# A change to a kernel

A Trainium2 kernel in raw Bass. Each change is traced through the code before it is run; then its result is given, and at the end why.

## The inputs

From the reference program:

~~~python
D_MODEL = 2048
BATCH = 1
SEQ = 256
DEPTH = 1
DEC_BATCH = 8
DEC_SEQ = 8
PAST_LEN = 2048
PAGE_SIZE = 128
MIX_WIDTH = D_MODEL // 2
RWKV_HEAD_DIM = 64
RWKV_HEADS = MIX_WIDTH // RWKV_HEAD_DIM
DECAY_RANK = 64
AAA_RANK = 64
GATE_RANK = 128
SGU_CHUNK = 128
SGU_GROUPS = 8
SGU_GROUP_DIM = MIX_WIDTH // SGU_GROUPS
XATTN_HEADS = 4
XATTN_HEAD_DIM = MIX_WIDTH // XATTN_HEADS
MEM_LEN = 256
N_BRANCH = 3
D_FF = 11 * D_MODEL // 4
CONV_WIDTH = 3
RMS_EPS = 1e-6
LN_EPS = 1e-5
GN_EPS = 64e-5
N_SHIFT = 3 * MIX_WIDTH + DECAY_RANK + AAA_RANK + GATE_RANK
N_IN = N_SHIFT + 2 * MIX_WIDTH + MIX_WIDTH + N_BRANCH * D_MODEL
kernel_name = 'rwkv7_sgu_memxattn_gated_hybrid_step'
_drawn_inputs = setup_inputs
def setup_inputs(seed: int = 0) -> dict:
    key = jax.random.key(seed)
    ks = iter(jax.random.split(key, 48))
    f32 = jnp.float32
    L, D, W, F2 = DEPTH, D_MODEL, MIX_WIDTH, 2 * D_FF
    nrm = lambda shape, s: jax.random.normal(next(ks), shape, f32) * s
    gain = lambda shape: 1.0 + nrm(shape, 0.05)
    return {
        'x_prompt': nrm((BATCH, SEQ, D), 1.0),
        'x_sample': nrm((DEC_BATCH, DEC_SEQ, D), 1.0),
        'mem_prompt': nrm((BATCH, MEM_LEN, D), 1.0),
        'state_wkv': nrm((L, DEC_BATCH, RWKV_HEADS, RWKV_HEAD_DIM, RWKV_HEAD_DIM), 0.3),
        'state_shift': nrm((L, DEC_BATCH, N_SHIFT), 1.0),
        'cache_mem_k': nrm((L, DEC_BATCH, MEM_LEN, XATTN_HEADS, XATTN_HEAD_DIM), 1.0),
        'cache_mem_v': nrm((L, DEC_BATCH, MEM_LEN, XATTN_HEADS, XATTN_HEAD_DIM), 1.0),
        'state_ffn_conv': nrm((L, DEC_BATCH, CONV_WIDTH - 1, F2), 1.0),
        'g_pre_mix': gain((L, D)),
        'w_in': nrm((L, D, N_IN), D ** -0.5),
        'mu_shift': jax.random.uniform(next(ks), (L, N_SHIFT), f32),
        'w0': jax.random.uniform(next(ks), (L, W), f32, -5.0, -0.5),
        'w_decay': nrm((L, DECAY_RANK, W), DECAY_RANK ** -0.5),
        'a0': nrm((L, W), 0.5),
        'w_aaa': nrm((L, AAA_RANK, W), AAA_RANK ** -0.5),
        'w_gate': nrm((L, GATE_RANK, W), GATE_RANK ** -0.5),
        'k_k': 0.85 + nrm((L, W), 0.05),
        'k_a': gain((L, W)),
        'r_k': nrm((L, RWKV_HEADS, RWKV_HEAD_DIM), 0.1),
        'lnx_w': gain((L, W)),
        'lnx_b': nrm((L, W), 0.02),
        'sgu_g': gain((L, W)),
        'sgu_b': nrm((L, W), 0.02),
        'w_s': nrm((L, SGU_GROUPS, SGU_CHUNK, SGU_CHUNK), SGU_CHUNK ** -0.5),
        'b_s': 1.0 + nrm((L, SGU_GROUPS, SGU_CHUNK), 0.1),
        'g_mem': gain((L, D)),
        'w_mem_k': nrm((L, D, W), D ** -0.5),
        'w_mem_v': nrm((L, D, W), D ** -0.5),
        'w_branch': nrm((L, N_BRANCH, W, D), W ** -0.5),
        'w_out': nrm((L, D, D), D ** -0.5),
        'g_post_mix': gain((L, D)),
        'g_pre_ffn': gain((L, D)),
        'w_up': nrm((L, D, F2), D ** -0.5),
        'conv_w': nrm((L, CONV_WIDTH, F2), CONV_WIDTH ** -0.5),
        'conv_b': nrm((L, F2), 0.02),
        'w_down': nrm((L, D_FF, D), D_FF ** -0.5),
        'g_post_ffn': gain((L, D)),
    }
def setup_inputs(seed=0):
    import zlib
    import numpy as np
    out = dict(_drawn_inputs(seed))
    spreads = {}
    factors = {'lnx_b': 6.371, 'sgu_b': 2.835, 'conv_b': 3.433}
    for name, (base, spread) in spreads.items():
        noise = np.random.default_rng([zlib.crc32(name.encode()), seed]).standard_normal(out[name].shape)
        drawn = base * np.exp(spread * noise) if base else spread * noise
        out[name] = __import__('jax').numpy.asarray(drawn.astype(out[name].dtype))
    for name, factor in factors.items():
        out[name] = (out[name] * factor).astype(out[name].dtype)
    return out
~~~

## The kernel

This version passes the check below. Parts that the changes do not touch are left out, as marked.

~~~python
from contextlib import ExitStack, contextmanager
import concourse.bass as bass
from concourse import mybir
F32 = mybir.dt.float32
F32R = mybir.dt.float32r
ALU = mybir.AluOpType
ACT = mybir.ActivationFunctionType
AX_X = mybir.AxisListType.X
ds = bass.ds
P = 128
D = 2048
KD = D // P
TP, NB, TB = 256, 8, 8
TS = NB * TB
T = TP + TS
W = D // 2
# ... lines 17 to 19 left out
NSH = 3 * W + 64 + 64 + 128
KSH = NSH // P
# ... lines 22 to 31 left out
EXT = TP + 1 + NB * (TB + 1)
# ... lines 33 to 36 left out
U_MEM, U_GUQ, U_RW = 0, 16, 40
U_BR = [66, 90, 114]
U_OUT, U_FFN, U_END = 138, 154, 286
T_MEM, T_GUQ, T_RW = 0, 8, 32
# ... lines 41 to 48 left out
for _name, _n in PARAMS:
# ... lines 50 to 52 left out
class Prog:
# ... lines 54 to 59 left out
    def do(self, ins, name=None):
        name = name or self.own
        ins.then_inc(self.sem(name), 1)
        self.n[name] = self.n.get(name, 0) + 1
        self.eng.wait_ge(self.sem(name), self.value(name))
    @contextmanager
    def loop(self, start, end, per):
        with self.eng.Fori(start, end) as i:
# ... lines 68 to 71 left out
            before = dict(self.n)
# ... lines 73 to 78 left out
def hybrid_step(nc, A, O):
    ctx = ExitStack()
    with ctx:
        sems = {}
        def S(name):
            if name not in sems:
                sems[name] = ctx.enter_context(nc.semaphore(name))
            return sems[name]
        def sb(name, shape, dt=F32):
            return ctx.enter_context(nc.sbuf_tensor(name, shape, dt))
        raw = [sb(f"raw{i}", [P, 2048]) for i in range(2)]
        hi = [sb(f"hi{i}", [P, 2048], F32R) for i in range(NS)]
        lo = [sb(f"lo{i}", [P, 2048], F32R) for i in range(NS)]
        ah = sb("ah", [P, KD, T], F32R)
        al_ = sb("al", [P, KD, T], F32R)
# ... lines 94 to 100 stand in the diff
        wk = sb("work", [P, 5120])
        zz = sb("small", [P, 1664])
        prm = sb("prm", [P, NPRM])
        ident = sb("ident", [P, P])
        ones = sb("ones", [P, P])
        blk = sb("head_ones", [P, P])
# ... lines 107 to 113 left out
        bank = [ctx.enter_context(nc.psum_tensor(f"bank{i}", [P, 512], F32)) for i in range(8)]
        mixf = mix[:, :, :].rearrange("p k t -> p (k t)")
# ... lines 116 to 123 left out
        def pcol(name, j, n=1):
            c = COL[name] + j
            return prm[:, c:c + n] if isinstance(c, int) else prm[:, ds(c, n)]
# ... lines 127 to 140 left out
        def load_unit(sp, src, c, k=0, i=0):
            if c >= 2 or k:
                count = lin(c - 1, k, i)
                if k:
                    count = sp.to_reg(count)
                    sp.wait_ge(S("hi_done"), 1)
                sp.wait_ge(S("hi_done"), count)
                sp.wait_ge(S("lo_done"), count)
            sp.dma_start(raw[c % 2][:, :].rearrange("p (k n) -> p k n", n=src.shape[2]), src)\
              .then_inc(S(f"raw_loaded{c % 2}"), 16)
# ... lines 151 to 153 left out
        def hi_unit(act, c, k=0, i=0, pk=None):
            if c >= U_END:
                return
            act.wait_ge(S(f"raw_loaded{c % 2}"), lin(16 * (c // 2 + 1), 8 * k, i))
            pe_left(act, c, k, i, 2 * k if pk is None else pk)
            act.activation(hi[c % NS][:, :], raw[c % 2][:, :], ACT.Copy).then_inc(S("hi_done"), 1)
        def lo_unit(dve, c, k=0, i=0, pk=None):
            if c >= U_END:
                return
            dve.wait_ge(S("hi_done"), lin(c + 1, k, i))
            pe_left(dve, c, k, i, 2 * k if pk is None else pk)
            dve.tensor_tensor(lo[c % NS][:, :], raw[c % 2][:, :], hi[c % NS][:, :], ALU.subtract)\
               .then_inc(S("lo_done"), 1)
        def bank_free(pe, t, k=0, i=0):
            if t >= 4:
                pe.wait_ge(S(f"tile_out{t % 4}"), lin(t // 4, k // 4, i))
# ... lines 170 to 173 left out
        def pe_group_steps(pe, u, t, xh, xl, units, uk=0, tk=0, i=0, chunks=None):
            for h in range(units):
                pe.wait_ge(S("lo_done"), lin(u + h + 1, uk, i))
                s = (u + h) % NS
                for c in range(2):
                    if h == 0:
                        bank_free(pe, t + c, tk, i)
                    for k in range(8):
                        if chunks and c == 0 and k % 4 == 0:
                            pe.wait_ge(S(chunks), 2 * h + k // 4 + 1)
                        o = 256 * k + 128 * c
                        last = three(pe, bank[(t + c) % 4][:, 0:T], hi[s][:, o:o + P], lo[s][:, o:o + P],
                                     xh[:, 8 * h + k, :], xl[:, 8 * h + k, :], h + k == 0, h == units - 1 and k == 7)
                        if k == 7:
                            last.then_inc(S("parts"), 1)
                        if k % 2:
                            yield
# ... lines 191 to 193 left out
        def tile_ready(eng, u, pk=0, i=0, part=2):
            eng.wait_ge(S("parts"), lin(parts_of(u) if part == 2 else parts_of(u) - 2 + part, pk, i))
        def kv(w, k0, n0, nk=8, nn=256):
            return w.rearrange("(kt p) n -> p kt n", p=P)[:, k0:k0 + nk, ds(n0, nn) if not isinstance(n0, int) else slice(n0, n0 + nn)]
        x_tok = [wk[:, 896:896 + D], wk[:, 896 + D:896 + 2 * D], qr[0:TS, 0:D]]
        mem_tok = [rwr[:, 0:D], rwr[:, D:2 * D]]
# ... lines 200 to 205 stand in the diff
        m_id = sb("m_id", [P, CH])
        half_b = sb("half_bias", [P, 2 * KW + 1])
        def pool_constants(pool, pp):
            def full(ap, v):
                pp.do(pool.memset(ap, v))
# ... lines 211 to 250 left out
        def sp_memory(sp):
            for k in range(2):
                sp.dma_start(mem_tok[k], A["mem_prompt"][128 * k:128 * k + 128, :]).then_inc(S("mem_in"), 16)
        def sp_parameters_and_x(sp):
            row = 0
            for name, n in PARAMS:
                src = A[name].rearrange("(r p) -> r p", p=P)
                k, at = n // P, 0
                while at < k:
                    m = min(k - at, P - row % P)
                    c = 128 * (row // P)
                    sp.dma_start(wk[row % P:row % P + m, c:c + 128], src[at:at + m, :]).then_inc(S("par_in"), 16)
# ... lines 263 to 267 left out
            for k in range(2):
                sp.dma_start(x_tok[k], A["x_prompt"][128 * k:128 * k + 128, :]).then_inc(S("x_in"), 16)
            sp.dma_start(x_tok[2], A["x_sample"]).then_inc(S("x_in"), 16)
        n_par, row = 2, 0
        for name, n in PARAMS:
            at, k = 0, n // P
            while at < k:
                m = min(k - at, P - row % P)
                n_par, at, row = n_par + 1, at + m, row + m
# ... lines 277 to 302 left out
            vv.do(dve.tensor_scalar(keep_mu[:, :], prm[:, COL["mu_shift"]:COL["mu_shift"] + KSH], -1.0, 1.0, ALU.mult, ALU.add))
# ... lines 304 to 316 left out
        def bc(ap, n):
            return ap.rearrange("p (a o) -> p a o", o=1).broadcast_to([ap.shape[0], ap.shape[1], n])
        def entry_pe(pe):
# ... lines 320 to 327 left out
            pe.transpose(bank[5][:, 256:336], wk[0:80, 768:896], ident[0:80, 0:80]).then_inc(S("entry_ps"), 1)
# ... lines 329 to 366 left out
        def mem_act(act, aa):
            for u in range(16):
# ... lines 369 to 375 left out
                if u % 4 == 3:
                    for t in range(2 * (u // 4), 2 * (u // 4) + 2):
# ... lines 378 to 382 left out
                        act.activation(mkv_stage[t % 4], bank[t % 4][:, :], ACT.Copy).then_inc(S(f"tile_out{t % 4}"), 1)
# ... lines 384 to 406 left out
        def mem_pool(pool):
            for t in range(8):
                pool.wait_ge(S(f"tile_out{t % 4}"), t // 4 + 1)
                g, tt = t // 2, t % 2
                dst = O["mem_k"] if g < 2 else O["mem_v"]
# ... lines 412 to 420 left out
        def split_x_dve(dve, vv):
            tile_ready(dve, 15)
            for c in range(4):
                dve.wait_ge(S("xn_hi"), c + 1)
                vv.do(dve.tensor_tensor(al_[:, 4 * c:4 * c + 4, :], mix[:, 4 * c:4 * c + 4, :], ah[:, 4 * c:4 * c + 4, :],
# ... lines 426 to 435 stand in the diff
            STEPS_RW.update({ps_: 2, pp_: 2, po_: 2})
        ORDER_RW = ["g0", "g1"] + [f"vt{f}" for f in range(6)] + ["wt0", "wt1", "rep"] + [f"gate{g}" for g in range(8)] + ["kt0"]
        for names in ATT_B:
            ORDER_RW += names
# ... lines 440 to 487 stand in the diff
        s0t = qr[:, 640:1152].rearrange("p (b v) -> p b v", b=NB)
        alm = qr[:, 1152:1664].rearrange("p (b t) -> p b t", b=NB)
# ... lines 490 to 498 left out
        kkv, av = rw[:, 24, 0:T], rw[:, 25, 0:T]
        sq = qr[:, 2316:2636]
        wlr = qr[:, 1920:2176]
        pend_p, pend_s = qr[:, 2176:2180], qr[:, 2180:2188]
# ... lines 503 to 509 stand in the diff
                   "R1", "RT1", "A4", "B4", "R2", "RT2", "Q", "QT", "Q2", "QT2", "QT4", "W1", "W2", "W3", "z", "za",
                   "X0", "SA0", "S0", "ssq"] + \
                [f"{m}{c}" for c in range(1, NCK) for m in ("X", "SA", "S")] + \
                ["X4", "SA4", "S4", "mean", "tr0", "tr1", "trp", "var", "g"]:
            PR[_n] = len(PR)
        NPR = len(PR)
        OUT = {}
        for _n in PR:
# ... lines 518 to 523 left out
        def shift_pool(pool):
            pool.wait_ge(S("shift_stage"), 2)
# ... lines 526 to 532 stand in the diff
                pool.dma_start(wlr[64:128, 0:128], A["w_aaa"][:, n]).then_inc(S("pair_in"), 16)
                for h in range(2):
                    dst = s0raw.rearrange("v (b h k) -> v b h k", b=NB, h=2)[:, :, h, :]
                    pool.dma_start(dst, A["state_wkv"][:, 2 * j + h].rearrange("b v k -> v b k")).then_inc(S("pair_in"), 16)
            def load_gate(j):
# ... lines 538 to 546 stand in the diff
                pool.wait_ge(S("ring_out"), OUT0 + N_OUT * j + OUT["trp"] + 1)
                for h in range(2):
                    src = s_out.rearrange("v (b h k) -> v b h k", b=NB, h=2)[:, :, h, :]
                    pool.dma_start(O["wkv_s"][:, 2 * j + h].rearrange("b v k -> v b k"), src).then_inc(S("state_stored"), 16)
                pool.dma_start(O["wkv_p"][2 * j:2 * j + 2].rearrange("h v k -> v h k"),
                               sp_out.rearrange("v (h k) -> v h k", h=2)).then_inc(S("state_stored"), 16)
                if j + 1 < KW:
                    pool.wait_ge(S("wkv_ps"), PS0 + NPR * (j + 1))
                    load_gate(j + 1)
                if j == 3:
                    pool.wait_ge(S("parts"), parts_of(U_BR[1] - 1))
                    for n, dst in enumerate((bh, bl)):
                        pool.dma_start(dst[:, :, :].rearrange("p k t -> p (k t)"), A["sgu_parts"][n]).then_inc(S("sgu_back"), 16)
# ... lines 560 to 586 left out
        def prepare_rest(dve, vv, j):
            vv.do(dve.scalar_tensor_tensor(out=rk, in0=row_(j), scalar=pcol("r_k", j), in1=row_(j + 8), op0=ALU.mult,
                                           op1=ALU.mult), "rk_ready")
# ... lines 590 to 612 stand in the diff
                 PR["kaT"]: 1, PR["R1"]: 1, PR["RT1"]: 1, PR["A4"]: 1, PR["B4"]: 3, PR["Q"]: 1, PR["Q2"]: 1,
# ... lines 614 to 616 left out
        assert sum(STEPS.values()) == 48
        UNIT_END = [next(p for p in range(NPR) if sum(STEPS.get(x, 0) for x in range(p + 1)) >= 8 * (j + 1)) for j in range(6)]
        def wkv_dve(dve, vv, n):
            u = U_BR[n]
            with vv.loop(4 * n, 4 * n + 4, PER_V) as i:
# ... lines 622 to 630 left out
                def ps(name, units_first=True):
# ... lines 632 to 711 left out
                dve.wait_ge(S("state_stored"), 48 * (i + 1))
# ... lines 713 to 726 left out
                tt(ym, ym, bon, ALU.add)
                ps("g")
# ... lines 729 to 731 left out
            return ap.rearrange("p (o t) -> p o t", o=1).broadcast_to([ap.shape[0], n, ap.shape[1]])
# ... lines 733 to 750 stand in the diff
                act.wait_ge(S("wkv_ps"), 1)
            aa.do(act.activation(ldx, pbank("z")[:, 0:T], ACT.Tanh, scale=0.5,
                                 bias=half_b[:, ds(j, 1) if ps else slice(0, 1)]), "low_out")
            if ps:
                ps("za")
            else:
                act.wait_ge(S("wkv_ps"), 2)
            aa.do(act.activation(av, pbank("za")[:, 0:T], ACT.Tanh, scale=0.5,
                                 bias=half_b[:, ds(j + 8, 1) if ps else slice(8, 9)]), "low_out")
            if ps:
                ps("X4")
            act.wait_ge(S("logs"), j + 1)
# ... lines 763 to 773 stand in the diff
            aa.do(act.activation(v_, row_(j + 16), ACT.Copy), "v_copied")
        def wkv_act(act, aa, n):
            with aa.loop(4 * n, 4 * n + 4, {"low_out": 2, "exps": 3, "kk_root": 1, "v_copied": 1, "gn_sqrt": 1}) as i:
                units = [0]
                def stream(p):
                    while units[0] < 6 and UNIT_END[units[0]] < p:
                        branch_act_unit(act, units[0], i)
                        units[0] += 1
                def ps(name):
                    stream(PR[name])
                    act.wait_ge(S("wkv_ps"), PS0 + NPR * i + PR[name] + 1)
                prepare_act(act, aa, i + 1, ps)
                ps("var")
                act.wait_ge(S("ring_out"), OUT0 + N_OUT * (i + 1))
                aa.do(act.activation(ysq, ysq, ACT.Sqrt), "gn_sqrt")
# ... lines 789 to 805 stand in the diff
            with pe.Fori(4 * n, 4 * n + 4) as i:
                done = [0]
                def stream():
                    for g in range(2):
                        cu, ct = u - 24 * n + 3 * g, t - 32 * n + 4 * g
                        yield from pe_group_steps(pe, cu, ct, ah, al_, 2, 6, 8, i)
# ... lines 812 to 816 left out
                steps = stream()
# ... lines 818 to 821 left out
                def begin(name, *needs):
# ... lines 823 to 829 left out
                    if p >= 3 and name != "g":
                        before = list(PR)[p - 3]
                        if before in OUT:
                            need.append(OUT[before])
                        else:
                            wait("low_out", 2 * i + 3 + (before == "za"))
# ... lines 836 to 947 left out
                end(pe.matmul(o[:, 0:T], wlr[:, 128:256], sg, start=True, stop=True))
# ... lines 949 to 960 stand in the diff
                            hi_unit(act, U_GUQ + 2 * g + 2 + h, 4, i)
                        for c in range(2):
# ... lines 963 to 973 stand in the diff
        vtok = mixf[:, 0:3072].rearrange("p (t c) -> p t c", t=3)
        ws_raw = mixf[:, 3072:4096].rearrange("p (g s) -> p g s", g=8)
        ws_t = mixf[:, 4096:5120].rearrange("p (g t) -> p g t", g=8)
        ws_s = zz[0:TS, 0:512].rearrange("p (g t) -> p g t", g=8)
        v_mu, v_rs = zz[:, 640:960], zz[:, 960:1280]
        bs_row = wk[0:1, 2560:5120].rearrange("p (g t) -> p g t", g=8)
        def sgu_pool(pool):
            pool.wait_ge(S("xn_lo"), 4)
            pool.dma_start(ws_raw, A["w_s"].rearrange("g t s -> t g s")).then_inc(S("ws_in"), 16)
# ... lines 983 to 985 left out
            for n, src in enumerate((bh, bl)):
# ... lines 987 to 993 stand in the diff
            dve.wait_ge(S("sgu_ps"), 1)
            vv.do(dve.tensor_scalar(v_mu, bank[4][:, 0:T], -1.0 / W, None, ALU.mult))
            vv.do(dve.tensor_tensor(gv, gv, bmid(v_mu, KW), ALU.add), "v_centred")
            dve.wait_ge(S("v_squares"), 1)
            vv.do(dve.tensor_reduce(v_rs, sq_v.rearrange("p (k t) -> p t k", k=KW), AX_X, ALU.add), "v_sum")
            beside.before("g1")
# ... lines 1000 to 1013 left out
            for g in range(8):
                vv.do(dve.tensor_tensor(ws_s[:, g, :].rearrange("p (b t) -> p b t", b=NB), bmid(bank[4][0:TS, 8 * g:8 * g + 8], NB),
                                        bc(m_e8[0:TS, :], 8), ALU.mult), "wss_out")
            for g in range(8):
                beside.before(f"gate{g}")
                dve.wait_ge(S("sgu_ps"), 12 + g)
                vv.do(dve.tensor_tensor(gu[:, g, :], gu[:, g, :], bank[4 + g % 4][:, 0:T], ALU.mult), "gated")
            dve.wait_ge(S("bh_ready"), 1)
            vv.do(dve.tensor_tensor(bl[:, :, :], gu, bh[:, :, :], ALU.subtract), "bl_ready")
        def sgu_act(act, aa, beside):
            act.wait_ge(S("v_centred"), 1)
            aa.do(act.activation(sq_v, wk[:, 2560:5120], ACT.Square), "v_squares")
            beside.before("g1")
            act.wait_ge(S("v_var"), 1)
            aa.do(act.activation(v_rs, v_rs, ACT.Sqrt), "v_std")
            for f in range(6):
                beside.before(f"vt{f}")
# ... lines 1031 to 1037 left out
            aa.do(act.activation(bs_row[:, :, TP:T].rearrange("o g (b t) -> o g b t", b=NB),
                                 bs_row[:, :, 0:64].rearrange("o g (b t) -> o g b t", b=NB)[:, :, 0:1, :].broadcast_to([1, 8, NB, 8]),
                                 ACT.Copy), "bs_samples")
# ... lines 1041 to 1049 stand in the diff
            def products(name):
                for _ in range(STEPS_RW.get(name, 0)):
                    next(steps)
            products("g0")
# ... lines 1054 to 1103 left out
        def attn_pool(pool):
            def load(b, dst, cache, mem, sem):
                src = A[cache][b].rearrange("(m p) h d -> p m (h d)", p=P) if b < NB else O[mem].rearrange("(m p) c -> p m c", p=P)
                pool.dma_start(dst, src).then_inc(S(sem), 16)
# ... lines 1108 to 1137 left out
        KT_BANK = (6, 7, 4, 6)
        KT_PS = (2, 3, 5, 6)
# ... lines 1140 to 1145 stand in the diff
                beside.before(f"sc{b}")
                softmax_max(dve, vv, b, base + 1)
# ... lines 1148 to 1150 left out
                beside.before(f"pt{b}")
# ... lines 1152 to 1163 left out
            for n in range(8):
# ... lines 1165 to 1167 left out
                beside.before(f"pp{n}")
# ... lines 1169 to 1171 left out
                    softmax_max(dve, vv, NB + n + 1, base + 3 * n + 2)
                beside.before(f"po{n}")
# ... lines 1174 to 1180 stand in the diff
                aa.do(act.activation(kts_[b % 2][:, 2 * f:2 * f + 2, :], bank[KT_BANK[f]][:, :].rearrange("p (d m) -> p d m", d=2),
                                     ACT.Copy), "kt_out")
            def exps(n):
                act.wait_ge(S("nmax"), n + 1)
                aa.do(act.activation(pr_, score_bank(n)[:, 0:MEM], ACT.Exp, bias=nmx, scale=XSCALE, accum_out=rsum), "exp_done")
# ... lines 1186 to 1189 left out
            for b in range(NB):
                beside.before(f"sc{b}")
                exps(b)
                beside.before(f"ka{b}")
                kts(b + 1, 0)
                kts(b + 1, 1)
                beside.before(f"kb{b}")
                kts(b + 1, 2)
                kts(b + 1, 3)
# ... lines 1199 to 1205 stand in the diff
            def products(name):
                for _ in range(STEPS_RW.get(name, 0)):
                    next(steps, None)
# ... lines 1209 to 1282 left out
            for n in range(8):
# ... lines 1284 to 1288 left out
                products(f"po{n}")
                pe.wait_ge(S("at_v"), 3 * NB + 2 * n + 1)
                pe.wait_ge(S("v_in"), 16 * (NB + 1))
                for c in range(2):
                    for m in range(2):
# ... lines 1294 to 1301 stand in the diff
            aa.do(act.activation(bh[:, :, :], q[:, :, 0:T], ACT.Copy), "bh_ready")
        def attn_split_dve(dve, vv):
# ... lines 1304 to 1310 stand in the diff
                for c in range(2):
                    t = T_BR[0] + 4 * (j // 3) + c
                    tile_ready(act, U_BR[0] + j, 12, i, c + 1)
                    act.wait_ge(S("gate_free"), 4 * i + 2 * (j // 3) + c + 1)
                    act.activation(gs[:, c, :], bank[t % 4][:, 0:T], ACT.Tanh, scale=0.5).then_inc(S(f"tile_out{t % 4}"), 1)
        def add_branch(dve, vv, n, g, c, i):
            tg = T_BR[0] + 4 * g + c
            tb = tg + 2
            dve.wait_ge(S(f"tile_out{tg % 4}"), 2 * i + tg // 4 + 1)
            tile_ready(dve, U_BR[0] + 3 * g + 2, 12, i, c + 1)
            gate = gs[:, c, :]
            dve.scalar_tensor_tensor(out=gate, in0=gate, scalar=1.0, in1=bank[tb % 4][:, 0:T],
                                     op0=ALU.add, op1=ALU.mult).then_inc(S(f"tile_out{tb % 4}"), 1)
            dve.wait_ge(S(f"tile_out{tb % 4}"), 2 * i + tb // 4 + 1)
# ... lines 1325 to 1353 left out
        def add_squares_dve(dve, n, k=0, i=0):
            dve.wait_ge(S("tile_squares"), lin(n + 1, k, i))
            dve.wait_ge(S("squares_added"), lin(n + (4 if n >= KD else 2), k, i))
            dve.tensor_tensor(red, red, gs[:, n % 2, :], ALU.add).then_inc(S("squares_added"), 1)
        def start_squares_dve(dve, before):
            for n in range(2):
                dve.memset(red, 0.0).then_inc(S("squares_added"), 1)
                dve.wait_ge(S("squares_added"), before + n + 1)
# ... lines 1362 to 1365 left out
        def out_act(act, aa):
# ... lines 1367 to 1370 left out
            with act.Fori(0, 4) as i:
                for g in range(2):
                    for h in range(2):
                        hi_unit(act, U_OUT + 2 * g + 2 + h, 4, i)
                    for c in range(2):
# ... lines 1376 to 1378 left out
                        act.activation(mo[:, ds(4 * i + 2 * g + c, 1), :].rearrange("p k t -> p (k t)"),
                                       bank[t % 4][:, 0:T], ACT.Copy).then_inc(S(f"tile_out{t % 4}"), 1)
        def out_dve(dve, vv):
# ... lines 1382 to 1385 left out
            dve.wait_ge(S("state_stored"), 48 * (KW + 1))
# ... lines 1387 to 1394 left out
        def rms_squares_act(act, aa, src, sq, ready=None):
# ... lines 1396 to 1425 left out
        def res_pool(pool, pp):
            pool.wait_ge(S("bl_ready"), 3)
            for k in range(2):
                pool.dma_start(x2_tok[k], A["x_prompt"][128 * k:128 * k + 128, :]).then_inc(S("x2_in"), 16)
            pool.dma_start(x2_tok[2], A["x_sample"]).then_inc(S("x2_in"), 16)
# ... lines 1431 to 1438 left out
        def res_act(act, aa):
            for t in range(4):
                act.wait_ge(S(f"tile_out{t}"), T_FFN // 4 + (1 if t < T_FFN % 4 else 0))
# ... lines 1442 to 1519 left out
        def ffn_act(act, aa):
            def rows(u, t, q, g, k=0, i=0):
                tk, pk = (24, 32) if k else (0, 0)
                for c in range(2):
# ... lines 1524 to 1528 left out
                    act.activation(smp_c(ext)[:, l, :, 2:2 + TB], bank[b][:, TP:T].rearrange("p (b t) -> p b t", b=NB),
                                   ACT.Copy).then_inc(S(f"tile_out{b}"), 1)
# ... lines 1531 to 1563 left out
            for g in range(5):
                hi_unit(act, U_END - 2 + g)
                for n in range(4 * g - 4, 4 * g) if g else ():
                    t = T_FFN + 8 + 24 * (NCH - 1) + n
                    act.wait_ge(S(f"tile_out{t % 4}"), t // 4 + 1)
                    square_act(act, KD + n, facc[:, n, :])
        def ffn_dve(dve, vv):
            def conv(t, q, k=0, i=0):
                l, half = q % 4, q // 4 % 2
                dst = cval if half else cgate
                dve.wait_ge(S(f"tile_out{t % 4}"), lin(t // 4 + 1, 6 if k else 0, i))
# ... lines 1575 to 1600 left out
            def down(u, t, g, k=0, i=0):
                for c in range(4):
# ... lines 1603 to 1606 left out
                    dve.tensor_tensor(f, f, bank[b][:, 0:T], ALU.add).then_inc(S(f"tile_out{b}"), 1)
                    dve.wait_ge(S(f"tile_out{b}"), lin(tt // 4 + 1, 6 if k else 0, i))
# ... lines 1609 to 1654 left out
        def end_act(act, aa):
            for t in range(4):
                act.wait_ge(S(f"tile_out{t}"), 434 // 4 + (1 if t < 434 % 4 else 0))
# ... lines 1658 to 1701 left out
        def end_sp(sp):
# ... lines 1703 to 1712 left out
            sp.wait_ge(S("state_stored"), 48 * (KW + 1))
# ... lines 1714 to 1716 left out
        def _(pool):
            pp = Prog(pool, S, "pool")
            pool_constants(pool, pp)
# ... lines 1720 to 1727 stand in the diff
        def _(sp):
            sp_memory(sp)
            for u in range(16):
                g = u // 4
# ... lines 1732 to 1747 stand in the diff
                        for h in range(2):
                            load_unit(sp, kv(A["w_in"], 8 * h, 512 * i + NSH + 3 * W + D * b + 256 * g), U_BR[n] + 3 * g + h, 6, i)
                        load_unit(sp, kv(A["w_branch"][b], 0, 512 * i + 256 * g), U_BR[n] + 3 * g + 2, 6, i)
            with sp.Fori(0, 4) as i:
# ... lines 1752 to 1773 left out
        def _(act):
            aa = Prog(act, S, "act")
            entry_act(act, aa)
            for u in range(NS):
# ... lines 1778 to 1791 stand in the diff
            out_act(act, aa)
# ... lines 1793 to 1796 left out
        def _(dve):
            vv = Prog(dve, S, "dve")
            entry_dve(dve, vv)
            for u in range(NS):
# ... lines 1801 to 1812 stand in the diff
            out_dve(dve, vv)
# ... lines 1814 to 1816 left out
        @block.tensor
# ... lines 1818 to 1829 stand in the diff
            out_pe(pe)
# ... lines 1831 to 1833 left out
_INS = {'x_prompt': (TP, D), 'x_sample': (TS, D), 'mem_prompt': (MEM, D), 'state_wkv': (NB, NH, HD, HD), 'state_shift': (NB, NSH),
# ... lines 1835 to 1857 left out
    for name, shape, _ in _OUTS:
# ... lines 1859 to 1863 left out
~~~

## The check

Each version is built for the chip and then run in the instruction-level simulator with its race detector on. The run must end, and the outputs must be finite and agree with the reference within bounds. A version can fail by a data race, a semaphore race, a deadlock, NaN or inf, wrong values, a read of memory that it has not written, or a refusal by the build. The simulator fills memory that was never written with NaN and refuses most reads of bytes that still belong to an earlier tile.

## Change 1, to the kernel above

~~~diff
--- before.py
+++ after.py
@@ -94,7 +94,7 @@
         bh = sb("bh", [P, KW, T], F32R)
         bl = sb("bl", [P, KW, T], F32R)
         mix = sb("mix", [P, KD, T])
-        rwr = sb("rw", [P, KSH * EXT])
+        rwr = sb("rw", [P, KSH * T + 256])
         rw = rwr[:, 0:KSH * T].rearrange("p (k t) -> p k t", k=KSH)
         qr = sb("q", [P, KW * XT_])
         q = qr[:, :].rearrange("p (k t) -> p k t", k=KW)
@@ -200,6 +200,7 @@
         mkv_stage = [rwr[:, 2 * D + 512 * j:2 * D + 512 * j + 512] for j in range(4)]
         shift_t = zz[:, 1400:1608].rearrange("p (b k) -> p b k", b=NB)
         last_t = rwr[:, KSH * T:KSH * T + 234]
+        sh_stage = rwr[:, KSH * T:KSH * T + 256]
         keep_mu = sb("keep_mu", [P, KSH])
         ss, rs = zz[:, 220:225], zz[:, 225:230]
         m_u = sb("m_u", [P, P])
@@ -426,10 +427,15 @@
                                         ALU.subtract), "xn_lo")
             for t in range(4):
                 dve.wait_ge(S(f"mem_stored{t}"), 32)
+            s8 = rw[:, :, TP:T].rearrange("p k (b t) -> p k b t", b=NB)
+            vv.do(dve.tensor_tensor(s8[:, :, :, 0], shift_t.rearrange("p b k -> p k b"), bc(pcol("mu_shift", 0, KSH), NB), ALU.mult),
+                  "shift_set")
         ATT_B = [(f"sc{b}", f"ka{b}", f"pt{b}", f"kb{b}", f"oo{b}", f"ot{b}") for b in range(NB)]
         ATT_P = [(f"ps{n}", f"pp{n}", f"po{n}") for n in range(8)]
-        STEPS_RW = {"g0": 4, "g1": 12, "vt0": 9, "vt4": 1, "vt5": 1, "wt0": 1, "wt1": 1, "rep": 2, "gate0": 5, "gate4": 1, "gate5": 1,
-                    "gate6": 1, "gate7": 1, "kt0": 12}
+        UNITS_W, U_W, T_W = 34, U_GUQ + 16, T_GUQ + 16
+        RW_ORDER = (12, 0, 4, 8, 1, 2, 3, 5, 6, 7, 9, 10, 11)
+        STEPS_RW = {"g0": 14, "g1": 16, "vt0": 16, "vt2": 1, "vt4": 2, "vt5": 2, "wt0": 2, "wt1": 2, "rep": 3, "gate0": 6, "gate2": 1, "gate4": 2,
+                    "gate5": 2, "gate6": 2, "gate7": 2, "kt0": 14, "wz": 16, "wq": 3}
         for sc, ka_, pt_, kb_, oo, ot in ATT_B:
             STEPS_RW.update({sc: 2, ka_: 2, pt_: 2, kb_: 2, oo: 1, ot: 2})
         for n, (ps_, pp_, po_) in enumerate(ATT_P):
@@ -440,48 +446,58 @@
         ORDER_RW.append("ps0")
         for n in range(8):
             ORDER_RW += ([f"ps{n + 1}"] if n < 7 else []) + [f"pp{n}", f"po{n}"]
+        ORDER_RW += ["wz", "wq"]
         AT_STEP, _n = {}, 0
         for name in ORDER_RW:
             _n += STEPS_RW.get(name, 0)
             AT_STEP[name] = _n
-        ALL_RW = 26 * 8
+        ALL_W = 8 * UNITS_W
+        assert AT_STEP["kt0"] >= 66 and _n <= ALL_W, (AT_STEP, ALL_W)
         class Beside:
             def __init__(self, lag, unit, group):
                 self.n, self.lag, self.unit, self.group = 0, lag, unit, group
             def due(self, step):
-                while self.n < 26 and 8 * (self.n + 1) + self.lag <= step:
+                while self.n < UNITS_W and 8 * (self.n + 1) + self.lag <= step:
                     self.unit(self.n)
                     if self.n % 2:
                         self.group(self.n // 2)
                     self.n += 1
             def before(self, name):
                 self.due(AT_STEP[name])
-        def rw_beside_act(act):
+        def beside_act(act):
             def unit(n):
-                hi_unit(act, U_RW + n + 2)
+                hi_unit(act, U_W + n + 2)
             def group(g):
                 for c in range(2):
-                    k, b = 2 * g + c, (T_RW + 2 * g + c) % 4
-                    tile_ready(act, U_RW + 2 * g + 1, part=c + 1)
-                    act.activation(rw[:, k, :], bank[b][:, 0:T], ACT.Copy, scale=keep_mu[:, k:k + 1])
+                    b = (T_W + 2 * g + c) % 4
+                    tile_ready(act, U_W + 2 * g + 1, part=c + 1)
+                    if g < 4:
+                        act.activation(q[:, 2 * g + c, 0:T], bank[b][:, 0:T], ACT.Copy).then_inc(S(f"tile_out{b}"), 1)
+                        continue
+                    k = 2 * RW_ORDER[g - 4] + c
+                    s8 = rw[:, k, TP:T].rearrange("p (b t) -> p b t", b=NB)
+                    p8 = bank[b][:, TP:T].rearrange("p (b t) -> p b t", b=NB)
+                    act.activation(rw[:, k, 0:TP], bank[b][:, 0:TP], ACT.Copy, scale=keep_mu[:, k:k + 1])
+                    act.activation(s8[:, :, 1:TB], p8[:, :, 1:TB], ACT.Copy, scale=keep_mu[:, k:k + 1])
                     act.activation(last_t.rearrange("p (s k) -> p s k", s=NB + 1)[:, :, k],
                                    bank[b][:, TP - 1:T].rearrange("p (s t) -> p s t", t=1)[:, 0:65:8, 0], ACT.Copy)\
                        .then_inc(S("rw_part"), 1)
             return Beside(1, unit, group)
-        def rw_beside_dve(dve):
+        def beside_dve(dve):
             def unit(n):
-                lo_unit(dve, U_RW + n + 2)
+                lo_unit(dve, U_W + n + 2)
             def group(g):
-                for c in range(2):
-                    k, t = 2 * g + c, T_RW + 2 * g + c
-                    b, mu = t % 4, pcol("mu_shift", k)
-                    dve.wait_ge(S("rw_part"), k + 1)
+                for c in range(2) if g >= 4 else ():
+                    k, b = 2 * RW_ORDER[g - 4] + c, (T_W + 2 * g + c) % 4
+                    mu = pcol("mu_shift", k)
+                    dve.wait_ge(S("rw_part"), 2 * (g - 4) + c + 1)
                     dve.scalar_tensor_tensor(out=rw[:, k, 1:TP], in0=bank[b][:, 0:TP - 1], scalar=mu, in1=rw[:, k, 1:TP],
                                              op0=ALU.mult, op1=ALU.add)
                     s8 = rw[:, k, TP:T].rearrange("p (b t) -> p b t", b=NB)
-                    dve.scalar_tensor_tensor(out=s8[:, :, 1:TB], in0=bank[b][:, TP:T].rearrange("p (b t) -> p b t", b=NB)[:, :, 0:TB - 1],
-                                             scalar=mu, in1=s8[:, :, 1:TB], op0=ALU.mult, op1=ALU.add)
-                    dve.scalar_tensor_tensor(out=s8[:, :, 0], in0=shift_t[:, :, k], scalar=mu, in1=s8[:, :, 0],
+                    p8 = bank[b][:, TP:T].rearrange("p (b t) -> p b t", b=NB)
+                    dve.scalar_tensor_tensor(out=s8[:, :, 1:TB], in0=p8[:, :, 0:TB - 1], scalar=mu, in1=s8[:, :, 1:TB],
+                                             op0=ALU.mult, op1=ALU.add)
+                    dve.scalar_tensor_tensor(out=s8[:, :, 0], in0=p8[:, :, 0], scalar=keep_mu[:, k:k + 1], in1=s8[:, :, 0],
                                              op0=ALU.mult, op1=ALU.add).then_inc(S(f"tile_out{b}"), 1)
             return Beside(2, unit, group)
         wa_in, sg = qr[:, 0:T], qr[:, T:2 * T]
@@ -503,7 +519,6 @@
         sp_out = qr[0:64, 2188:2316]
         s_out = zz[0:64, 640:1664]
         s0raw = zz[64:128, 640:1664]
-        sh_stage = zz[:, 1400:1656]
         RING = (4, 5, 7)
         PR = {}
         for _n in ["s0t", "bonus", "A", "B", "Bk", "Cb", "Ck", "beT", "kaT", "vT", "A2", "B2",
@@ -526,7 +541,7 @@
             pool.dma_start(O["shift_p"], sh_stage[0:KSH, 0:128]).then_inc(S("state_stored"), 16)
             pool.dma_start(O["shift_s"][0:102, :], sh_stage[KSH:128, 0:128]).then_inc(S("state_stored"), 16)
             pool.dma_start(O["shift_s"][102:208, :], sh_stage[0:106, 128:256]).then_inc(S("state_stored"), 16)
-        def wkv_pool(pool):
+        def wkv_pool(pool, pp):
             def load(j):
                 n = slice(128 * j, 128 * j + 128)
                 pool.dma_start(wlr[0:64, 0:128], A["w_decay"][:, n]).then_inc(S("pair_in"), 16)
@@ -538,9 +553,10 @@
                 pool.dma_start(wlr[:, 128:256], A["w_gate"][:, 128 * j:128 * j + 128]).then_inc(S("gate_in"), 16)
             pool.wait_ge(S("at_v"), 3 * NB + 16)
             pool.wait_ge(S("bl_ready"), 2)
-            pool.wait_ge(S("state_stored"), 48)
             load(0)
             load_gate(0)
+            pp.do(pool.memset(mixf, 0.0), "mix_zero")
+            shift_pool(pool)
             for j in range(KW):
                 pool.wait_ge(S("wkv_ps"), PS0 + NPR * j + PR["s0t"] + 1)
                 load(min(j + 1, KW - 1))
@@ -590,23 +606,32 @@
             vv.do(dve.tensor_copy(pend_p, pt[:, 0:TP].rearrange("p (c t) -> p c t", c=NCK)[:, :, CH - 1]))
             vv.do(dve.tensor_copy(pend_s, pt[:, TP:T].rearrange("p (b t) -> p b t", b=NB)[:, :, TB - 1]))
         alm_own = qr[:, 1152:1152 + 72 * NB].rearrange("p (b t) -> p b t", b=NB)[:, :, 0:TB]
-        def wkv_start_dve(dve, vv):
+        def wkv_start_dve(dve, vv, beside):
             for t in range(4):
-                dve.wait_ge(S(f"tile_out{t}"), 14 if t >= 2 else 15)
+                dve.wait_ge(S(f"tile_out{t}"), (T_RW + 8) // 4)
             vv.do(dve.memset(alm, 0.0), "low_in")
             vv.do(dve.memset(xs_, 0.0), "ring_out")
             vv.do(dve.memset(sa_, 0.0), "gated_out")
             dve.wait_ge(S("sig_g"), 3)
             vv.do(dve.tensor_scalar(sg, sg, 0.5, 0.5, ALU.mult, ALU.add), "low_ready")
+            beside.before("wz")
             prepare_kk(dve, vv, 0)
+            beside.before("wq")
             dve.wait_ge(S("wkv_ps"), 3)
             vv.do(dve.tensor_scalar(sq, pbank("ssq")[:, 0:T], 1e-24, None, ALU.max), "ring_out")
             prepare_logs(dve, vv, 0)
+            beside.due(AT_STEP["wq"] + 8)
             prepare_k(dve, vv, 0)
+            beside.due(AT_STEP["wq"] + 12)
             prepare_norm(dve, vv, 0)
             prepare_al(dve, vv, 0)
+            beside.due(AT_STEP["wq"] + 20)
             prepare_ops(dve, vv, 0)
             prepare_rest(dve, vv, 0)
+            beside.due(10 ** 6)
+            for t in range(4):
+                dve.wait_ge(S(f"tile_out{t}"), 14 if t >= 2 else 15)
+            dve.wait_ge(S("mix_zero"), 1)
             for c in range(2):
                 vv.do(dve.memset(gs[:, c, :], 0.0), "gate_free")
         STEPS = {PR["s0t"]: 1, PR["bonus"]: 2, PR["A"]: 1, PR["B"]: 7, PR["Bk"]: 1, PR["Cb"]: 1, PR["beT"]: 1,
@@ -733,18 +758,17 @@
         PER_V = {"dve": 26, "kk_sq": 1, "logs": 1, "ring_out": N_OUT, "rk_ready": 1, "ops_ready": 1, "r_ready": 1,
                  "sam_ready": 1, "y_out": 1, "ym_sq": 1, "gated_out": 1, "gate_free": 4}
         def shift_act(act, aa):
-            for t in range(4):
-                act.wait_ge(S(f"tile_out{t}"), 14 if t >= 2 else 15)
-            for n in range(2):
-                act.wait_ge(S("last_ps"), n + 1)
-                m = 128 if n == 0 else 106
-                aa.do(act.activation(sh_stage[0:m, 128 * n:128 * n + 128], bank[4 + n][0:m, 0:128], ACT.Copy), "shift_stage")
-        def wkv_start_act(act, aa):
+            act.wait_ge(S("last_ps"), 1)
+            aa.do(act.activation(sh_stage[:, 0:128], bank[6][:, 0:128], ACT.Copy), "shift_stage")
+            aa.do(act.activation(sh_stage[0:106, 128:256], bank[6][0:106, 128:256], ACT.Copy), "shift_stage")
+        def wkv_start_act(act, aa, beside):
             act.wait_ge(S("low_in"), 1)
             aa.do(act.activation(wa_in[0:64, :], rw[0:64, 24, 0:T], ACT.Tanh), "sig_g")
             aa.do(act.activation(wa_in[64:128, :], rw[64:128, 24, 0:T], ACT.Copy), "sig_g")
             aa.do(act.activation(sg, rw[:, 25, 0:T], ACT.Tanh, scale=0.5), "sig_g")
-        def prepare_act(act, aa, j, ps=None):
+        def prepare_act(act, aa, j, ps=None, beside=None):
+            if beside:
+                beside.before("wq")
             if ps:
                 ps("z")
             else:
@@ -763,11 +787,15 @@
             aa.do(act.activation(pt, cum, ACT.Exp), "exps")
             aa.do(act.activation(cum, cum, ACT.Exp, scale=-1.0), "exps")
             aa.do(act.activation(ldx, ldx, ACT.Exp), "exps")
+            if beside:
+                beside.due(AT_STEP["wq"] + 12)
             if ps:
                 act.wait_ge(S("ring_out"), OUT0 + N_OUT * (j - 1) + OUT["ssq"] + 1)
             else:
                 act.wait_ge(S("ring_out"), 2)
             aa.do(act.activation(sq, sq, ACT.Sqrt), "kk_root")
+            if beside:
+                beside.due(10 ** 6)
             if ps:
                 ps("mean")
             act.wait_ge(S("ops_ready"), j + 1)
@@ -789,17 +817,24 @@
                 stream(NPR)
         def shift_pe(pe):
             pe.wait_ge(S("rw_part"), KSH)
-            pe.transpose(bank[4][:, 0:128], last_t[:, 0:128], ident[:, :]).then_inc(S("last_ps"), 1)
-            pe.transpose(bank[5][0:106, 0:128], last_t[:, 128:234], ident[:, :]).then_inc(S("last_ps"), 1)
+            pe.transpose(bank[6][:, 0:128], last_t[:, 0:128], ident[:, :])
+            pe.transpose(bank[6][0:106, 128:256], last_t[:, 128:234], ident[:, :]).then_inc(S("last_ps"), 1)
             pe.wait_ge(S("shift_stage"), 2)
-        def wkv_start_pe(pe):
+        def wkv_start_pe(pe, steps):
+            def products(n):
+                for _ in range(n):
+                    next(steps, None)
+            products(STEPS_RW["wz"])
             pe.wait_ge(S("low_ready"), 1)
             pe.wait_ge(S("pair_in"), 64)
             for h, name in enumerate(("z", "za")):
                 r = slice(64 * h, 64 * h + 64)
                 pe.matmul(pbank(name)[:, 0:T], wlr[r, 0:128], wa_in[r, :], start=True, stop=True).then_inc(S("wkv_ps"), 1)
+            products(STEPS_RW["wq"])
             pe.wait_ge(S("kk_sq"), 1)
             pe.matmul(pbank("ssq")[:, 0:T], blk[:, :], sq, start=True, stop=True).then_inc(S("wkv_ps"), 1)
+            products(ALL_W)
+            shift_pe(pe)
             pe.wait_ge(S("low_out"), 2)
         def wkv_pe(pe, n):
             u, t = U_BR[n], T_BR[n]
@@ -949,12 +984,12 @@
                 assert next(steps, 0) == 0
         gu = wk[:, 0:2560].rearrange("p (k t) -> p k t", k=KW)
         gv = wk[:, 2560:5120].rearrange("p (k t) -> p k t", k=KW)
-        def guq_pe(pe):
-            with pe.Fori(0, 6) as i:
+        def guv_pe(pe):
+            with pe.Fori(0, 4) as i:
                 for g in range(2):
                     pe_group(pe, U_GUQ + 2 * g, T_GUQ + 2 * g, ah, al_, 2, 4, 4, i, None if g else "xn_lo")
-        def guq_act(act):
-            for n, dst in enumerate((gu, gv, q)):
+        def guv_act(act):
+            for n, dst in enumerate((gv, gu)):
                 with act.Fori(2 * n, 2 * n + 2) as i:
                     for g in range(2):
                         for h in range(2):
@@ -963,11 +998,10 @@
                             t = T_GUQ + 2 * g + c
                             tile_ready(act, U_GUQ + 2 * g + 1, 8, i, c + 1)
                             o = dst[:, ds(4 * i - 8 * n + 2 * g + c, 1), 0:T].rearrange("p k t -> p (k t)")
-                            act.activation(o, bank[t % 4][:, 0:T], ACT.Copy if n == 2 else ACT.Gelu_apprx_tanh)\
-                                .then_inc(S(f"tile_out{t % 4}"), 1)
-        def guq_dve(dve, vv):
+                            act.activation(o, bank[t % 4][:, 0:T], ACT.Gelu_apprx_tanh).then_inc(S(f"tile_out{t % 4}"), 1)
+        def guv_dve(dve, vv):
             vv.do(dve.memset(q[:, :, T:XT_], 0.0), "q_pad")
-            with dve.Fori(0, 6) as i:
+            with dve.Fori(0, 4) as i:
                 for h in range(4):
                     lo_unit(dve, U_GUQ + 2 + h, 4, i)
         sq_v = mixf[:, 0:2560]
@@ -987,7 +1021,7 @@
                 pool.dma_start(A["sgu_parts"][n], src[:, :, :].rearrange("p k t -> p (k t)")).then_inc(S("sgu_away"), 16)
         def sgu_dve(dve, vv, beside):
             for t in range(4):
-                dve.wait_ge(S(f"tile_out{t}"), T_RW // 4)
+                dve.wait_ge(S(f"tile_out{t}"), T_W // 4)
             gvt = gv.rearrange("p k t -> p t k")
             vv.do(dve.tensor_reduce(v_mu, gvt, AX_X, ALU.add), "v_sum")
             beside.before("g0")
@@ -1041,9 +1075,9 @@
             beside.before("gate7")
             act.wait_ge(S("gated"), 8)
             aa.do(act.activation(bh[:, :, :], gu, ACT.Copy), "bh_ready")
-        def rw_steps(pe):
-            for n in range(13):
-                yield from pe_group_steps(pe, U_RW + 2 * n, T_RW + 2 * n, ah, al_, 2, 0, 0, 0)
+        def beside_steps(pe):
+            for n in range(UNITS_W // 2):
+                yield from pe_group_steps(pe, U_W + 2 * n, T_W + 2 * n, ah, al_, 2, 0, 0, 0)
         def sgu_pe(pe, steps):
             def end(ins):
                 ins.then_inc(S("sgu_ps"), 1)
@@ -1140,6 +1174,8 @@
         def attn_dve(dve, vv, beside):
             def queries(b):
                 vv.do(dve.tensor_copy(qb, q[:, :, TP + 8 * b:TP + 8 * b + 32]), "qb")
+            for t in range(4):
+                dve.wait_ge(S(f"tile_out{t}"), T_RW // 4)
             queries(0)
             for b in range(NB):
                 base = at_base(b)
@@ -1174,7 +1210,6 @@
                 dve.wait_ge(S("at_ps"), base + 3 * n + 3 + ahead)
                 vv.do(dve.tensor_copy(q[:, 2 * h:2 * h + 2, 128 * t:128 * t + 128],
                                       bank[6][:, 0:256].rearrange("p (d t) -> p d t", d=2)), "at_v")
-            beside.due(10 ** 6)
         def attn_act(act, aa, beside):
             def kts(b, f):
                 act.wait_ge(S("at_ps"), at_base(b - 1) + KT_PS[f] if b else f + 1)
@@ -1199,7 +1234,6 @@
             for n in range(8):
                 beside.before(f"pp{n - 1}" if n else "ps0")
                 exps(NB + n)
-            beside.due(10 ** 6)
         def attn_pe(pe, steps):
             def end(ins):
                 ins.then_inc(S("at_ps"), 1)
@@ -1294,8 +1328,6 @@
                         last = pe.matmul(bank[6][:, 128 * c:128 * c + 128], vb[:, m, 256 * h + 128 * c:256 * h + 128 * c + 128],
                                          pr_t[:, 128 * m:128 * m + 128], start=m == 0, stop=m == 1)
                 end(last)
-            for _ in steps:
-                pass
         def attn_split_act(act, aa):
             act.wait_ge(S("at_v"), 3 * NB + 16)
             act.wait_ge(S("sgu_away"), 32)
@@ -1304,7 +1336,6 @@
             dve.wait_ge(S("bh_ready"), 2)
             dve.wait_ge(S("sgu_away"), 32)
             vv.do(dve.tensor_tensor(bl[:, :, :], q[:, :, 0:T], bh[:, :, :], ALU.subtract), "bl_ready")
-            vv.do(dve.memset(mixf, 0.0))
         def branch_act_unit(act, j, i):
             hi_unit(act, U_BR[0] + j + 2, 6, i)
             if j % 3 == 1:
@@ -1720,8 +1751,7 @@
             mem_pool(pool)
             sgu_pool(pool)
             attn_pool(pool)
-            shift_pool(pool)
-            wkv_pool(pool)
+            wkv_pool(pool, pp)
             res_pool(pool, pp)
             end_pool(pool, pp)
         @block.sync
@@ -1732,16 +1762,15 @@
                 if u == 2:
                     sp_parameters_and_x(sp)
                 load_unit(sp, kv(A["w_mem_k"] if g < 2 else A["w_mem_v"], 4 * (u % 4), 512 * (g % 2), 4, 512), u)
-            with sp.Fori(0, 6) as i:
-                for g in range(2):
-                    for h in range(2):
-                        load_unit(sp, kv(A["w_in"], 8 * h, 512 * i + NSH + 256 * g), U_GUQ + 2 * g + h, 4, i)
-            for h in range(2):
-                load_unit(sp, kv(A["w_in"], 8 * h, 0), U_RW + h)
-            with sp.Fori(0, 6) as i:
-                for g in range(2):
-                    for h in range(2):
-                        load_unit(sp, kv(A["w_in"], 8 * h, 512 * i + 256 * (g + 1)), U_RW + 2 + 2 * g + h, 4, i)
+            for n, at in enumerate((NSH + W, NSH)):
+                with sp.Fori(2 * n, 2 * n + 2) as i:
+                    for g in range(2):
+                        for h in range(2):
+                            load_unit(sp, kv(A["w_in"], 8 * h, 512 * i + at - 1024 * n + 256 * g), U_GUQ + 2 * g + h, 4, i)
+            for n in range(UNITS_W // 2):
+                at = NSH + 2 * W + 256 * n if n < 4 else 256 * RW_ORDER[n - 4]
+                for h in range(2):
+                    load_unit(sp, kv(A["w_in"], 8 * h, at), U_W + 2 * n + h)
             for n, b in enumerate((2, 1, 0)):
                 with sp.Fori(0, 4) as i:
                     for g in range(2):
@@ -1778,14 +1807,15 @@
                 hi_unit(act, u)
             mem_act(act, aa)
             split_x_act(act, aa)
-            guq_act(act)
-            beside = rw_beside_act(act)
+            guv_act(act)
+            beside = beside_act(act)
             sgu_act(act, aa, beside)
             attn_act(act, aa, beside)
+            attn_split_act(act, aa)
+            beside.before("wz")
+            wkv_start_act(act, aa, beside)
+            prepare_act(act, aa, 0, None, beside)
             shift_act(act, aa)
-            attn_split_act(act, aa)
-            wkv_start_act(act, aa)
-            prepare_act(act, aa, 0)
             for n in range(2):
                 wkv_act(act, aa, n)
             branch_act(act, aa)
@@ -1801,12 +1831,12 @@
                 lo_unit(dve, u)
             mem_dve(dve, vv)
             split_x_dve(dve, vv)
-            guq_dve(dve, vv)
-            beside = rw_beside_dve(dve)
+            guv_dve(dve, vv)
+            beside = beside_dve(dve)
             sgu_dve(dve, vv, beside)
             attn_dve(dve, vv, beside)
             attn_split_dve(dve, vv)
-            wkv_start_dve(dve, vv)
+            wkv_start_dve(dve, vv, beside)
             for n in range(2):
                 wkv_dve(dve, vv, n)
             branch_dve(dve, vv)
@@ -1818,12 +1848,11 @@
         def _(pe):
             entry_pe(pe)
             mem_pe(pe)
-            guq_pe(pe)
-            steps = rw_steps(pe)
+            guv_pe(pe)
+            steps = beside_steps(pe)
             sgu_pe(pe, steps)
             attn_pe(pe, steps)
-            shift_pe(pe)
-            wkv_start_pe(pe)
+            wkv_start_pe(pe, steps)
             for n in range(2):
                 wkv_pe(pe, n)
             branch_pe(pe)
~~~

### Trace

1. Hunks in order.
 - `rwr` becomes KSH*T+256 columns; `sh_stage` moves from `zz` to its tail, over `last_t`.
 - `split_x_dve` gains `shift_set`, filling column 0 of each sample in `rw`.
 - `STEPS_RW`, `UNITS_W`=34, `U_W`=32, `T_W`=24, `RW_ORDER`: query units join the units run beside.
 - `beside_act`/`beside_dve`: groups 0-3 copy to `q`, groups 4-16 build `rw`.
 - `wkv_pool`: no `state_stored` wait before `load(0)`; Pool zeroes `mixf` (`mix_zero`), then `shift_pool`.
 - `wkv_start_*` and `prepare_act` interleave the remaining units; the shift transposes use bank 6.
 - `guv_*`: two projections, `gv` first. `sgu_dve` waits `T_W // 4`; `attn_dve` waits `T_RW // 4`.
 - Drains at attention's end and the DVE memset of `mixf` go. SP loads and call order follow.

2. Size and extent. KSH=26, T=320, EXT=329: 8554 columns become 8576, 88 bytes more per partition. `last_t` is 8320..8554 and `sh_stage` 8320..8576, both inside.

3. Numbering. Units 32+34=66=`U_BR[0]`. Tiles 24..57: banks 0 and 1 receive 15 in all, banks 2 and 3 receive 14, matching `14 if t >= 2 else 15`. `RW_ORDER` holds each of 0..12 once. SP loads, n=0, i=0: NSH+W (`gv`); n=1, i=2: 1024+NSH-1024=NSH (`gu`). Queries start at NSH+2W. `dst` index `4*i - 8*n + 2*g + c` spans 0..7 for both. `guv_act` at i=3 prepares through unit 33; `unit(0)` prepares 34. No gap or repetition.

4. Is `shift_set` safe? It writes in `rwr`, which held `mem_tok` and `mkv_stage`. `tile_ready(dve, 15)` covers the memory matmuls and `mem_stored{t}` at 32 the stores, both ahead of it. `shift_t` and `prm` are filled in entry code that is left out; the DVE's `keep_mu` already reads `mu_shift` in entry. Act then writes only `rw[:, k, 0:TP]` and `s8[:, :, 1:TB]`, so column 0 survives. The DVE adds `p8[:, :, 0]` times `keep_mu` to it. That is keep·p0 + mu·shift, the old value. Each instruction has one PSUM tensor input, which the Trainium skill's PSUM page allows.

5. Step totals. g0 14, g1 30, vt0 46, vt2 47, vt4 49, vt5 51, wt1 55, rep 58, gate0 64, gate2 65, gate7 73, kt0 87. Eight sample rounds of 11 give 175; eight prompt rounds of 6 give 223; wz 239, wq 242. ALL_W=272. Both assert conditions hold.

6. Start of the SGU. PE g0 runs 14 steps in units 0 and 1, whose parts `guv` prepared. DVE `before("g0")` at 14 does n=0 (10), giving unit 2. PE g1 reaches 30, in unit 3, needing DVE n=1 (18), done in `before("g1")` after `sgu_ps` 1, which precedes g1 in `sgu_pe`'s design; Act's n=1 waits only for unit 1. PE at rep (58) enters unit 7 at step 57, needing DVE n=5 (50). The DVE lines between g1 and gate0 are left out, so which name services it is not visible. Where the DVE calls `before` a name ahead of waiting on that name's product, a larger count is also served; nothing printed contradicts that arrangement.

7. Are queries ready? `attn_dve` waits 8 on all four `tile_out`, tiles up to 31, of which 24..31 are from Act groups 0-3. Group 3 comes at n=7, threshold 65; Act reaches `gate7` at 73 before attention. PE finishes unit 7 at step 64. `queries(0)` follows the wait. Closed.

8. Does `wkv_start_dve` wait on itself? It needs count 10, tiles through 39, group 7, n=15 at 130. At `po7`, 223, the DVE has done n up to 26 (218), groups through 12. Tiles 32..39 are k=24,25,0,1,8,9,16,17: they include the rows pair 0 uses. Satisfied.

9. Could the interleaved start hang? PE stops attention at 223, inside unit 27.
 - wz to 239: unit 28 uses DVE n=26, already done; its banks need group 12, done. Unit 29 needs DVE n=27, issued after `sig_g` 3. Act's `before("wz")` reaches n=28 (233), needing PE unit 28 only, then waits `low_in`, issued before the DVE's `sig_g` wait. So `sig_g`, `low_ready` and DVE n=27 and 28 follow.
 - PE at 239 awaits `low_ready` and `pair_in` 64; `load(0)` issues exactly four DMAs after `at_v` 40 and `bl_ready` 2. Then z, za and wq to 242; unit 30 uses DVE n=28 and group 13's banks.
 - Act `before("wq")`: n=29 (241) needs unit 29, completed at 240. DVE n=29 (242) follows, after `prepare_kk`; `kk_sq` frees ssq.

10. The tail. DVE `due(250)` does n=30, needing hi unit 32, Act's n=30 at `due(254)`; Act gets there after `logs`, which `prepare_logs` signals earlier. Act then takes `ring_out` 2, already given, gives `kk_root`, and drains. Its n=33 needs PE unit 33, hence DVE n=31 (258), reached at `due(262)` after `prepare_norm`, for which `kk_root` is already given. Act's n=31 needs unit 31, fed by n=29; n=32 needs unit 32, fed by n=30, with banks freed by group 14. DVE then signals `ops_ready` and drains 32 and 33. PE goes to `shift_pe`; `rw_part` reaches 26. Act finishes `prepare_act` and enters `shift_act`. No cycle.

11. Is the `sh_stage` overlap a write over live data? Act writes only after `last_ps` 1, on the second transpose. The Trainium skill's tensor page says matmuls complete in program order, so the first has also read `last_t`. Bank 6 last served `po7`, read before `at_v` 40 and so before `low_ready`. PE waits `shift_stage` 2 before it may reuse it. Columns 0:128 and 128:256 match the stores.

12. Is Pool's memset ordered? `at_v` 40 follows the last attention product, and `bl_ready` 2 follows both splits, so earlier users of `mixf` are done. The DVE waits `mix_zero` 1 before opening `gate_free`. It precedes `shift_pool`, so the shift cannot hold it back.

13. Can dropping the 48 wait hurt? `load(0)` writes `s0raw` in `zz`; the shift stage no longer lives there and `shift_t` was last read in `split_x_dve`. The first `state_stored` 48 can be met only by the three shift stores: pair 0's stores wait on pair 0's `trp`, whose state tile the DVE's `48 * (i + 1)` wait guards. Not ambiguous on the printed lines.

14. PSUM. Beside units use banks 0-3; preparation uses `RING` 4, 5, 7 and bank 6. Act increments `rw_part` on the third activation of a tile, in its FIFO, before the DVE reads that bank. For query tiles Act alone increments `tile_out`, and PE's `bank_free` at tile 32 separates those from the DVE's increments.

15. Weighing. No fault follows from the printed lines. The riskiest new access is `sh_stage` over `last_t`, closed by `act.wait_ge(S("last_ps"), 1)`; the riskiest schedule, the start interleave, closes by the counts in 9 and 10. Residual doubt is the unprinted SGU lines in 6 and hidden buffer placements. The forecast is a pass.

Verdict before the run: it passes the check (chance of passing: 75 in 100).

### Result

The version deadlocked.

~~~text
DeadlockException: Deadlock detected!
simulate(): machine quiescent with 6 timeline(s) still parked — deadlock:
  Core 0: DVE waits for ACT, ACT waits for DVE.
  The program has branches, so an instruction said to be still to come may never run.
  Core 0: DVE is stuck at I-2945 (EventSemaphore, just before kernel.py:165): hi_done (Sem141) is 34 and must be >= 35. ACT I-1395 (Activation, kernel.py:159) would add 1, but comes 2 instructions after I-1391, where ACT is stuck; 77 more instructions would add to it.
  Core 0: ACT is stuck at I-1391 (Activation, kernel.py:1059): v_centred (Sem159) is 0 and must be >= 1. DVE I-2950 (TensorTensor, kernel.py:1030) would add 1, but comes 3 instructions after I-2945, where DVE is stuck.
  Core 0: PL is stuck at I-173 (DMACopy, kernel.py:1018): vt_out (Sem112) is 0 and must be >= 6. ACT I-1420 (Activation, kernel.py:1067) would add 1, but comes 17 instructions after I-1391, where ACT is stuck; 5 more instructions would add to it.
  Core 0: SP is stuck at I-544 (EventSemaphore, just before kernel.py:149): hi_done (Sem141) is 34 and must be >= 35. ACT I-1395 (Activation, kernel.py:159) would add 1, but comes 2 instructions after I-1391, where ACT is stuck; 77 more instructions would add to it.
  Core 0: PE is stuck at I-7184 (EventSemaphore, just before kernel.py:171): lo_done (Sem142) is 34 and must be >= 35. DVE I-2946 (TensorTensor, kernel.py:165) would add 1, but comes 1 instruction after I-2945, where DVE is stuck; 77 more instructions would add to it.
~~~

## Trying a fix

The DVE waits for `hi_done` 35 (it is 34) before the lo half of unit 34; Act waits for `v_centred` 1, which the DVE gives three instructions later. Change 1 raises `STEPS_RW["g0"]` from 4 to 14. In `beside_dve`, unit n=0 falls due at 8 + 2 = 10, so `beside.before("g0")` in `sgu_dve` now issues it, ahead of `v_centred`. Act's n=0 is due at 9, but `sgu_act` first calls `beside.before("g1")` after both `v_centred` and `v_squares`. With 4 steps the DVE call did nothing. PE, SP and Pool only follow. Act has to issue hi unit 34 before it waits for `v_centred`. A `before("g0")` there supplies it and keeps the new step counts; the printed attention calls already pair up.

~~~diff
--- before.py
+++ after.py
@@ -1056,4 +1056,5 @@
             vv.do(dve.tensor_tensor(bl[:, :, :], gu, bh[:, :, :], ALU.subtract), "bl_ready")
         def sgu_act(act, aa, beside):
+            beside.before("g0")
             act.wait_ge(S("v_centred"), 1)
             aa.do(act.activation(sq_v, wk[:, 2560:5120], ACT.Square), "v_squares")
~~~

At 14 steps the new call issues only n=0, hi unit 34. It needs raw data already allowed by `hi_done` 33 and PE's unit 32, complete at step 8 of `g0`. No group is due, so nothing else moves. The DVE then passes 35 and reaches `v_centred`. The risk lies in what this hid: the larger counts at `vt0`, `rep` and the gates meet calls in left-out lines, and the later start interleave and buffer reuse have not yet run. Chance of passing: 70 in 100.

The patched version passed the check.

The run confirms the added call and that nothing behind it stops the program; the patched version was not run on a chip. The patch cures the fault and keeps the new counts. `v_squares` now also waits for whatever hi unit 34 needs. That this is "PE's unit 32, complete at step 8" is a guess: `pe_left` and `NS` are left out. No printed line shows a second fault.

## Why change 1 failed

Each engine runs its own stream in order, so a unit issued ahead of an engine's signal makes that signal wait for the unit's producer. The rule comes from the code and the message. Before the change 10 > 4 protected these lines: the DVE issued no unit at `g0`. A chip would hang too, since the Trainium skill's page on hangs lists unsatisfiable semaphore waits as a cause.

The trace in hindsight. Step 6 went wrong. It says "DVE `before("g0")` at 14 does n=0 (10), giving unit 2" and treats that as done. It never asked whether Act serves `g0` at all. For Act it checked only what n=1 needs from PE, not where n=0 is issued relative to `act.wait_ge(S("v_centred"), 1)`.

Writing the openings of `sgu_act` and `sgu_dve` side by side closes the cycle. The doubt placed on unprinted SGU lines was misplaced: the deciding lines are printed. Step 6's closing claim, that "a larger count is also served; nothing printed contradicts that arrangement", is also false: the DVE calls `before("g0")` ahead of its wait on `sgu_ps` 1, and the larger count is what makes it wait for a unit that Act has not issued.

Step 15's statement that no fault follows from the printed lines falls with step 6. The threshold arithmetic in steps 5, 7, 9 and 10 recounts correctly, and the pass of the patched version is consistent with the later interleave holding.

To carry over. When step counts that pace interleaved units on several engines change, or the calls that use them move, recompute for each engine which unit each call now issues, and check that the engine producing that unit's input issues it before it waits for any signal that the consumer gives only after that call.
